# A change to a kernel

A Trainium2 kernel in raw Bass. Each change is traced through the code before it is run; then its result is given, and at the end why.

## The inputs

From the reference program:

~~~python
D_MODEL = 1024
BATCH = 1
SEQ = 256
DEPTH = 1
HEAD_DIM = 64
DIL_PAIRS = ((128, 1), (512, 4), (2048, 16))
DIL_HEADS_PER_GROUP = 4
DIL_HEADS = DIL_HEADS_PER_GROUP * len(DIL_PAIRS)
DIL_WIDTH = DIL_HEADS * HEAD_DIM
DIL_OUT_WIDTH = DIL_HEADS_PER_GROUP * HEAD_DIM
SWA_WINDOW = 128
SWA_Q_HEADS = 8
SWA_KV_HEADS = 2
SWA_Q_WIDTH = SWA_Q_HEADS * HEAD_DIM
SWA_KV_WIDTH = SWA_KV_HEADS * HEAD_DIM
ROPE_THETA = 500000.0
ROPE_DIM = HEAD_DIM // 4
D_FF = 4 * D_MODEL
BLOCK = 128
EPS = 1e-6
NEG = -1e30
IN_SIZES = (DIL_WIDTH, DIL_WIDTH, DIL_WIDTH, SWA_Q_WIDTH, SWA_KV_WIDTH, SWA_KV_WIDTH, D_MODEL, D_MODEL)
IN_WIDTH = sum(IN_SIZES)
DEPTH_2 = 2
MIX_WIDTH = D_MODEL
DIFF_WIDTH = MIX_WIDTH // 2
DIFF_HEADS = DIFF_WIDTH // (2 * HEAD_DIM)
SWA_WIDTH = MIX_WIDTH - DIFF_WIDTH
SWA_Q_HEADS_2 = SWA_WIDTH // HEAD_DIM
SWA_GROUP = SWA_Q_HEADS_2 // SWA_KV_HEADS
WINDOW = 128
D_FF_2 = ((8 * D_MODEL // 3 + 127) // 128) * 128
ROPE_THETA_2 = 10000.0
LN_EPS = 1e-5
def setup_inputs(seed=0):
    out = dict(first_inputs(seed))
    for name, value in second_inputs(seed + 1).items():
        if name != "x":
            out[name + "_2"] = value
    return out
def setup_inputs(seed=0):
    import zlib
    import numpy as np
    out = dict(_drawn_inputs(seed))
    spreads = {}
    factors = {'ln1_g': 8.0,
     'q_norm_a': 8.0,
     'k_norm_a': 8.0,
     'q_norm_b': 8.0,
     'k_norm_b': 8.0,
     'sinks': 64.0,
     'ln2_g': 9.488,
     'diff_lambda_2': 2.891,
     'diff_subln_g_2': 8.0,
     'swa_sink_2': 64.0}
    for name, (base, spread) in spreads.items():
        noise = np.random.default_rng([zlib.crc32(name.encode()), seed]).standard_normal(out[name].shape)
        drawn = base * np.exp(spread * noise) if base else spread * noise
        out[name] = __import__('jax').numpy.asarray(drawn.astype(out[name].dtype))
    for name, factor in factors.items():
        out[name] = (out[name] * factor).astype(out[name].dtype)
    return out
~~~

## The kernel

This version passes the check below. Parts that the changes do not touch are left out, as marked.

~~~python
import math
from contextlib import ExitStack
import numpy as np
import concourse.bass as bass
from concourse import mybir
P = 128
TOK = 256
TT = TOK // P
DM = 1024
KD = DM // P
HD = 64
N1 = 5120
# ... lines 13 to 18 left out
DK2, DV2, SQ2, SK2, SV2 = 512, 1024, 1536, 2048, 2176
# ... lines 20 to 28 left out
ROPES = ROPE1 + ROPE2
# ... lines 30 to 35 left out
BW = 512
# ... lines 37 to 45 left out
FFN_S = FF2 // FFN_H
P_SQ, P_SKV, P_DQ, P_DK, P_DV, P_ALL = 0, 2, 3, 5, 7, 9
# ... lines 48 to 51 left out
L_PROJ = 3 * FFN_S
L_WOUT = L_PROJ + P_ALL
L_FFN2 = L_WOUT + 4
L_UNITS = L_FFN2 + 3 * FFN_S
U_ALL = U_LAYER + LAYERS * L_UNITS
UNITS = 16
XT1 = 4
QK1_TILES, QK2_TILES = 17, 13
QK1_BANKS, QK2_BANKS = 9, 7
# ... lines 61 to 70 stand in the diff
def mlp_down(s):
    return U_MLP + (4 * s + 4 if s < MLP_S - 1 else 4 * s + 2)
def ffn_up(s):
    return 3 * s - 1 if s else 0
def ffn_down(s):
    return 3 * s + 4 if s < FFN_S - 1 else 3 * s + 2
FIRST_RING, RING = (0, 1, 2, 3, 4), (2, 3, 5, 6, 0, 1)
SLOT_OF = [FIRST_RING[u % 5] if u < U_MLP else RING[(u - U_MLP) % 6] for u in range(U_ALL)]
def earlier(u):
    return max((v for v in range(u) if SLOT_OF[v] == SLOT_OF[u]), default=None)
# ... lines 81 to 91 left out
def build(nc, x, positions, ln1_g, w_in, q_norm_a, k_norm_a, q_norm_b, k_norm_b, sinks, w_branch_a,
# ... lines 93 to 109 left out
    with ctx:
        def sb(name, shape, dt=F32, at=None):
            if at is None:
                return ctx.enter_context(nc.sbuf_tensor(name, shape, dt))
            return nc.alloc_sbuf_tensor_at(name, shape, dt, offset=at)
        def sem(name):
            return ctx.enter_context(nc.semaphore(name))
        KB = 1024
# ... lines 118 to 120 left out
        at_ln, at_rope = at_xres + 40 * KB, at_xres + 48 * KB
# ... lines 122 to 127 left out
        raw = [sb(f"raw{j}", [P, UB], at=a) for j, a in enumerate(raw_at)]
        wlo = [sb(f"wlo{j}", [P, UB], F32R, at=a) for j, a in enumerate(raw_at)]
        whi = [sb(f"whi{j}", [P, UB], F32R, at=a) for j, a in enumerate(hi_at)]
        xres = sb("xres", [P, TT, DM], at=at_xres)
        xt_hi = sb("xt_hi", [P, KD, TOK], F32R, at=at_xt)
        xt_lo = sb("xt_lo", [P, KD, TOK], F32R, at=at_xt + 8 * KB)
        ht_hi = [sb(f"ht_hi{j}", [P, BW // P, TOK], F32R, at=a) for j, a in enumerate((at_ht, at_spare))]
        ht_lo = [sb(f"ht_lo{j}", [P, BW // P, TOK], F32R, at=a + 4 * KB) for j, a in enumerate((at_ht, at_spare))]
        ln_g = sb("ln_g", [P, DM], at=at_ln)
        ln_b = sb("ln_b", [P, DM], at=at_ln + 4 * KB)
        rope = sb("rope", [P, 4, 8 * ROPE2], at=at_rope)
        gates = sb("gates", [P, TT, 2 * DM], at=at_gates)
        proj1 = sb("proj1", [P, TT, QKV1], at=at_att)
        qkt1 = sb("qkt1", [P, QK1_TILES, TOK], at=at_att + 24 * KB)
        ebuf1 = [sb(f"ebuf1_{j}", [P, 3 * TOK], at=at_att + (41 + 3 * j) * KB) for j in range(3)]
        ptb1 = [sb(f"ptb1_{j}", [P, 3 * TOK], at=at_att + (50 + 3 * j) * KB) for j in range(2)]
        square1 = sb("square1", [P, 2 * DIL_W], at=at_att + 56 * KB)
        normed = sb("normed", [P, TT, DM], at=at_att)
        hid_a = sb("hid_a", [P, TT, BW], at=at_att + 8 * KB)
        hid_b = sb("hid_b", [P, TT, BW], at=at_att + 12 * KB)
        proj2 = sb("proj2", [P, TT, N2], at=at_att)
# ... lines 149 to 154 stand in the diff
        ot_lo = sb("ot_lo", [P, KD, TOK], F32R, at=at_spare)
        where = [little_at]
        def little(name, shape, dt=F32):
            at = where[0]
            where[0] += -(-math.prod(shape[1:]) * (2 if dt == BF16 else 4) // 32) * 32
            assert where[0] <= at_xres
            return sb(name, shape, dt, at)
        mask = little("mask", [P, 6, TOK], BF16)
        ident = little("ident", [P, P])
        dist = little("dist", [P, P], I32)
        dist4 = little("dist4", [P, 2, P], I32)
        gain = little("gain", [P, 4, HD])
        pos_i = little("pos_i", [P, 2, TT], I32)
        pos_f = little("pos_f", [P, 2, TT])
        inv = little("inv", [P, ROPES])
        ang = little("ang", [P, TT, ROPES])
        turns = little("turns", [P, TT, ROPES])
        part = little("part", [P, TT, ROPES])
        cosb = little("cosb", [P, TT, ROPES])
        sinb = little("sinb", [P, TT, ROPES])
        half = little("half", [P, 24])
        ssum = little("ssum", [P, 24])
        rstd = little("rstd", [P, 24])
        stats = little("stats", [P, TT, 2, 6])
        mv = little("mv", [P, TT, 2])
        lrs = little("lrs", [P, TT])
        top = little("top", [P, 4, 2])
        ntop = little("ntop", [P, 4, 2])
        nsink = little("nsink", [P, 4, 2])
        scratch = little("scratch", [P, 1])
        esink = little("esink", [P, 4, 2])
        den = little("den", [P, 4, 2])
        rden = little("rden", [P, 4, 2])
        sink1 = little("sink1", [P, 8])
        sink2 = little("sink2", [P, LAYERS, 8])
        neg_sink2 = little("neg_sink2", [P, LAYERS, 8])
        dlam = little("dlam", [P, LAYERS, 4, HD])
        dprod = little("dprod", [P, LAYERS, 2, HD])
# ... lines 193 to 199 stand in the diff
        drs = little("drs", [P, TT * 4])
        mixed = proj1[:, :, DM:2 * DM]
        mix_b = proj1[:, :, 2 * DM:3 * DM]
        ps = ctx.enter_context(nc.psum_tensor("ps", [P, 8, BW], F32))
        loaded = [sem(f"loaded{j}") for j in range(len(raw))]
        hi_done = sem("hi_done")
        lo_done = sem("lo_done")
# ... lines 207 to 237 left out
        pt_out = sem("pt_out")
        o_ready = sem("o_ready")
        o_out = sem("o_out")
# ... lines 241 to 245 left out
        o_act = sem("o_act")
        drs_ready = sem("drs_ready")
# ... lines 248 to 259 left out
        def load(sp, u, dst, src):
            if EARLIER[u] is not None:
# ... lines 262 to 270 left out
        def load_ffn_in(sp, u, w, s):
            for j in range(2):
                if EARLIER[u + j] is not None:
# ... lines 274 to 277 left out
                                 ).then_inc(loaded[SLOT_OF[u + j]], 16)
        def load_window_rows(sp, u, l, col):
            if EARLIER[u] is not None:
                sp.wait_ge(used, EARLIER[u] + 1)
            for r in range(KV):
                row = BW + r * 4 * HD
                sp.dma_start(rows_of(u)[r * HD:(r + 1) * HD, :, :],
# ... lines 285 to 296 stand in the diff
                if s == 2:
                    load_ln(sp, n, l, 2 * f)
            load_rows(sp, u + ffn_down(FFN_S - 1), wo[FFN_S - 1])
        block = ctx.enter_context(nc.Block())
        @block.sync
        def _(sp):
            for t in range(TT):
# ... lines 304 to 321 left out
            for j in range(2):
                load_rows(sp, mlp_down(MLP_S - 1) + j, w_down_r[MLP_S - 1, :, 2 * j:2 * j + 2, :])
            for l in range(LAYERS):
                u, n = U_LAYER + L_UNITS * l, XT1 * (l + 1)
                load_ffn(sp, u, 0, l, n)
                load_strip(sp, u + L_PROJ + P_SQ, w_in2_r[l], SQ2)
# ... lines 328 to 334 stand in the diff
                for h in range(2):
                    load(sp, u + L_WOUT + 2 + h, rows_of(u + L_WOUT + 2 + h), w_out2_r[l][:, 0:4, h * BW:(h + 1) * BW])
                load_ffn(sp, u + L_FFN2, 1, l, n + 3)
            for t in range(TT):
                for h in range(2):
                    cols = slice(h * BW, (h + 1) * BW)
# ... lines 341 to 343 left out
        def split_hi(act, u):
            j = SLOT_OF[u]
            act.wait_ge(loaded[j], 32 * TURN[u])
            act.activation(whi[j][:, :], raw[j][:, :], ACT.Copy).then_inc(hi_done, 1)
        def split_lo(dve, u):
            j = SLOT_OF[u]
            dve.wait_ge(hi_done, u + 1)
            dve.tensor_tensor(wlo[j][:, :], raw[j][:, :], whi[j][:, :].bitcast(F32), ALU.subtract).then_inc(lo_done, 1)
# ... lines 352 to 372 left out
        def _(pool):
# ... lines 374 to 395 left out
            for kind in range(5):
                pool.affine_select(out=mask[:, kind, P:TOK], in_=mask[:, kind, P:TOK], compare_op=ALU.is_ge,
# ... lines 398 to 410 left out
            for l in range(LAYERS):
                q = 3 * l
                norm_pool(pool, q)
                for j in range(HALF):
                    pool.wait_ge(o_act, UNITS * l + HALF + j + 1)
                    rsqrt(pool, drs[:, j:j + 1], dss[:, j:j + 1], 1.0 / (2 * HD), EPS2, drs_ready)
# ... lines 417 to 428 left out
        def xt_bank(banks, t, b, m):
            return ps[:, banks[2 * t + b], 0:m * P].rearrange("p (k n) -> p k n", k=m)
        def xt_act(act, n, tiles=KD, toks=range(TT), banks=XT_BANKS):
            for t in toks:
                for b in range(2):
                    m = min(4, tiles - 4 * b)
                    act.wait_ge(xt_tr, 4 * n + 2 * t + b + 1)
                    act.activation(xt_hi[:, 4 * b:4 * b + m, t * P:(t + 1) * P], xt_bank(banks, t, b, m),
                                   ACT.Copy).then_inc(xt_hi_done, 1)
        def paired(ap, heads):
            return ap.rearrange("p (g r d) -> p r g d", r=KV, d=HD)[:, heads // 4]
        def read_strip(act, done, parts, banks, func=ACT.Copy, scale=1.0):
            act.wait_ge(used, done)
            for t in range(TT):
                for col, width, dst in parts:
                    src, d = ps[:, banks[t], col:col + width], dst(t)
# ... lines 445 to 448 left out
        def read_proj1(act, s):
# ... lines 450 to 454 left out
            elif c < KB1 < c + BW:
# ... lines 456 to 462 left out
        def read_qk(act, events, bank0, banks):
            for e in events:
                m = min(2, QK1_TILES - 2 * e)
                act.wait_ge(qk_tr, e + 1)
                act.activation(qkt1[:, 2 * e:2 * e + m, :],
                               ps[:, bank0 + e % banks, 0:m * TOK].rearrange("p (k n) -> p k n", k=m),
                               ACT.Copy).then_inc(qk_out, 1)
        def set_of(u):
            b = 2 + 2 * (u % 2)
            return ps[:, b:b + 2, :].rearrange("p b n -> p (b n)")
        def width_of(u):
            return (DIL_G if u < HALF else KV) * P * (u % TT + 1)
        def exps(act, u):
            act.wait_ge(top_ready, u + 1)
            i, e = u % 4, ebuf1[u % 3]
            if u < HALF:
                w = width_of(u)
                act.activation(e[:, 0:w], e[:, 0:w], ACT.Exp, bias=ntop[:, i, 0:1],
                               accum_out=den[:, i, 0:1]).then_inc(e_ready, 1)
                return
            w = width_of(u) // KV
            for r in range(KV):
                o = act.activation(e[:, r * w:(r + 1) * w], e[:, r * w:(r + 1) * w], ACT.Exp,
                                   bias=ntop[:, i, r:r + 1], accum_out=den[:, i, r:r + 1])
            o.then_inc(e_ready, 1)
            g = (u - HALF) // TT
# ... lines 489 to 492 left out
        def read_pt(act, u):
            w = width_of(u)
            act.wait_ge(pt_ready, u + 1)
            if u >= 2:
                act.wait_ge(o_ready, u - 1)
            act.activation(ptb1[u % 2][:, 0:w], set_of(u)[:, 0:w], ACT.Copy).then_inc(pt_out, 1)
        def window_unit(f):
            return f // TT, f % TT
        def diff_unit(f):
            return (f - HALF) % 4, (f - HALF) // 4
        def layer_set(f):
            b = 2 + 2 * (SET_TURNS.index(f) % 2)
            return ps[:, b:b + 2, :]
        def layer_exps(act, l, f):
            act.wait_ge(top_ready, UNITS * (l + 1) + f + 1)
            i, e = f % 4, ebuf2[f % 3]
            for r in range(KV):
                if f < HALF:
                    n, src = TOK + 1, e[:, r, 0:TOK + 1]
                else:
                    n, src = TOK, layer_set(f)[:, r, 0:TOK]
# ... lines 514 to 529 stand in the diff
            act.activation(qkt2[:, tile:tile + m, :], ps[:, bank, 0:m * TOK].rearrange("p (k n) -> p k n", k=m),
                           ACT.Copy).then_inc(qk_out, 1)
        def read_window_v(act, l, t):
            act.wait_ge(rope_read, 8 * l + 3 + t)
            act.activation(proj2[:, t, SV2:SV2 + KV * HD], ps[:, 6 + t, KV * HD:2 * KV * HD], ACT.Copy).then_inc(v_read, 1)
        def read_diff_v(act, l, u, t):
            if t == 0:
                act.wait_ge(dv_tile, l + 1)
            else:
                act.wait_ge(used, u + L_PROJ + P_ALL)
            act.activation(proj2[:, t, DV2:DV2 + BW], ps[:, t, :], ACT.Copy).then_inc(v_read, 1)
        def heads_act(act, n, t):
            act.wait_ge(xt_tr, 4 * n + 2 * t + 2)
            act.activation(ot_hi[:, 0:4, t * P:(t + 1) * P], ps[:, 2 + t, :].rearrange("p (k n) -> p k n", k=4),
                           ACT.Copy).then_inc(xt_hi_done, 2)
        def head_square(act, i):
# ... lines 546 to 549 left out
            act.activation(square1[:, 0:heads * HD], proj1[:, i % 2, col:col + heads * HD], ACT.Square).then_inc(head_sq, 1)
        def rms_act(act, i, toks=range(TT)):
            for t in toks:
                if i > 0:
                    act.wait_ge(res_ready, t + 1)
                act.activation(normed[:, t, :], xres[:, t, :], ACT.Square,
                               accum_out=mv[:, t, 1:2]).then_inc(rms_sum, 1)
        def hidden_act(act, g, u, par, ffn, early=None, toks=range(TT)):
            w = FFN_H if ffn else BW
            for t in toks:
                if early is not None and t == 0:
# ... lines 561 to 563 left out
                act.activation(hid_a[:, t, 0:w], ps[:, 2 * par + t, 0:w], ACT.Silu if ffn else ACT.Relu).then_inc(hid_act, 1)
        def ht_act(act, g, par, ffn, toks=range(TT)):
            k = (FFN_H if ffn else BW) // P
            for t in toks:
                act.wait_ge(hid_tr, 2 * g + t + 1)
                act.activation(ht_hi[par][:, 0:k, t * P:(t + 1) * P], ps[:, 2 * par + t, 0:k * P].rearrange("p (k n) -> p k n", k=k),
                               ACT.Copy).then_inc(ht_hi_done, 1)
        def ffn_act(act, u, g, f, after):
            def chunk(s):
                hidden_act(act, g + s, u + ffn_up(s) + 1, s % 2, True)
                split_hi(act, u + ffn_down(s))
                ht_act(act, g + s, s % 2, True)
            act.activation(scratch[:, :], ident[:, 0:1], ACT.Silu)
            for s in range(FFN_S - 1):
                if s > 0:
                    chunk(s - 1)
                for j in range(2):
                    split_hi(act, u + ffn_up(s + 1) + j)
            chunk(FFN_S - 2)
            e = FFN_S - 1
            split_hi(act, u + ffn_down(e))
            for v in after[:1]:
                split_hi(act, v)
            hidden_act(act, g + e, u + ffn_up(e) + 1, e % 2, True, f + 1, (0,))
            for v in after[1:]:
                split_hi(act, v)
# ... lines 590 to 593 left out
        def _(act):
# ... lines 595 to 597 left out
            split_hi(act, 0)
            xt_act(act, 0, toks=(0,))
            split_hi(act, 1)
            xt_act(act, 0, toks=(1,))
            for s in range(S1_SOLID):
                if s > 0:
                    read_proj1(act, s - 1)
                for j in range(2):
                    split_hi(act, 2 * s + 2 + j)
                if s == 2:
                    act.wait_ge(ang_ready, 1)
                    act.activation(sinb[:, :, :], ang[:, :, :], ACT.Sin)
                    act.activation(cosb[:, :, :], part[:, :, :], ACT.Sin).then_inc(trig_ready, 1)
# ... lines 611 to 619 left out
            for i in range(UNITS + 2):
# ... lines 621 to 630 left out
                if i in STEP_SPLITS:
                    split_hi(act, STEP_SPLITS[i])
            xt_act(act, 1, 6)
            split_hi(act, U_WOUT1)
            split_hi(act, U_WOUT1 + 1)
            xt_act(act, 2, toks=(0,))
            split_hi(act, U_WOUT1 + 2)
            xt_act(act, 2, toks=(1,))
            split_hi(act, U_WOUT1 + 3)
            split_hi(act, mlp_up(0))
            split_hi(act, mlp_up(0) + 1)
# ... lines 642 to 645 left out
            for s in range(MLP_S):
                if s > 0:
                    hidden_act(act, s - 1, mlp_up(s - 1) + 1, 1 - s % 2, False)
                    split_hi(act, mlp_down(s - 1))
                    ht_act(act, s - 1, 1 - s % 2, False)
                    split_hi(act, mlp_down(s - 1) + 1)
                if s < MLP_S - 1:
                    for j in range(2):
                        split_hi(act, mlp_up(s + 1) + j)
            e = MLP_S - 1
            hidden_act(act, e, mlp_up(e) + 1, e % 2, False)
            split_hi(act, mlp_down(e))
            ht_act(act, e, e % 2, False)
            split_hi(act, mlp_down(e) + 1)
            for j in range(2):
                split_hi(act, U_LAYER + j)
            xt_act(act, XT1)
            for l in range(LAYERS):
                u, g, n = U_LAYER + L_UNITS * l, MLP_S + 2 * FFN_S * l, XT1 * (l + 1)
                ffn_act(act, u, g, 2 * l, (u + L_PROJ, u + L_PROJ + 1))
                xt_act(act, n + 1, toks=(0,))
                split_hi(act, u + L_PROJ + 2)
                xt_act(act, n + 1, toks=(1,))
                for v in (3, 4, 5):
                    split_hi(act, u + L_PROJ + v)
                act.activation(scratch[:, :], ident[:, 0:1], ACT.Exp)
                for e in range(2):
                    layer_read_qk(act, l, e, 2 + e, 8 + 2 * e, 2)
                for t in range(TT):
# ... lines 675 to 688 stand in the diff
                    if i < UNITS:
                        layer_exps(act, l, i)
# ... lines 691 to 701 stand in the diff
                ffn_act(act, u + L_FFN2, g + FFN_S, 2 * l + 1, () if last else (u + L_UNITS, u + L_UNITS + 1))
                if not last:
                    xt_act(act, n + 4)
        def xt_dve(dve, n, tiles=KD, toks=range(TT), banks=XT_BANKS):
            for t in toks:
                for b in range(2):
                    m = min(4, tiles - 4 * b)
# ... lines 709 to 712 left out
        def maxima(dve, u):
# ... lines 714 to 717 left out
            if u < HALF:
                w = width_of(u)
                n = w // DIL_G
                dve.tensor_tensor_reduce(e[:, 0:w].rearrange("p (g n) -> p g n", g=DIL_G),
                                         s[:, 0:w].rearrange("p (g n) -> p g n", g=DIL_G),
                                         mask[:, 0:DIL_G, TOK - n:TOK], SCALE, -3e38, ALU.add, ALU.max, top[:, i, 0:1])
# ... lines 724 to 726 left out
            g, w = (u - HALF) // TT, width_of(u) // KV
            dve.tensor_scalar(nsink[:, i, :], sink1[:, g:8:4], -1.0, None, ALU.mult)
            for r in range(KV):
                dve.tensor_tensor_reduce(e[:, r * w:(r + 1) * w], s[:, r * BW:r * BW + w], mask[:, 3, TOK - w:TOK],
# ... lines 731 to 733 left out
        def reciprocals(dve, u):
            i = u % 4
            if u < HALF:
# ... lines 737 to 739 left out
            dve.wait_ge(esink_ready, u - HALF + 1)
# ... lines 741 to 743 left out
        def read_out(dve, u):
            dve.wait_ge(o_ready, u + 1)
            o, qt = ps[:, 6 + u % 2, :], u % TT
            if u < HALF:
                cols = [u // TT * HD]
            else:
                cols = [OA_W + (4 * r + (u - HALF) // TT) * HD for r in range(KV)]
# ... lines 751 to 753 left out
            m.then_inc(o_out, 1)
        def rotate_out(dve, l, part, t, bank, ready):
            heads = 2 if part == P_SKV else 8
            col = {P_SQ: SQ2, P_SKV: SK2, P_DQ: 0, P_DK: DK2}[part]
            x = ps[:, bank, 0:heads * HD].rearrange("p (h d) -> p h d", d=HD)
            c, s = (z[:, 0 if part in (P_SQ, P_DQ) else 1, t:t + 1, :].to_broadcast([P, heads, HD]) for z in (cos2, sin2))
            t1, t2 = (rope[:, 2 * j:2 * j + 2, :].rearrange("p j n -> p (j n)")[:, 0:heads * HD] for j in range(2))
# ... lines 761 to 765 left out
            dst = proj2[:, t, col:col + heads * HD]
            if part == P_SQ:
# ... lines 768 to 783 left out
        def layer_max(dve, l, f):
# ... lines 785 to 787 left out
            if f < HALF:
                g, t = window_unit(f)
                dve.tensor_copy(e[:, :, TOK:TOK + 1], sink2[:, l, g:8:4].unsqueeze(2))
                dve.wait_ge(s_ready, b + f + 1)
                for r in range(KV):
                    dve.tensor_tensor_reduce(e[:, r, 0:TOK], s[:, r, 0:TOK], mask[:, 4 + t, :],
# ... lines 794 to 799 left out
            dve.tensor_reduce(ntop[:, i, :], s[:, :, 0:TOK], AX.X, ALU.max, negate=True).then_inc(top_ready, 1)
        def layer_probs(dve, l, f):
# ... lines 802 to 805 left out
            if f >= HALF:
                dve.tensor_tensor(rden[:, i, 1:2], rden[:, i, 1:2], lam[:, l:l + 1], ALU.mult)
                dve.drain()
            m = dve.tensor_scalar(e[:, 1, 0:TOK], e[:, 1, 0:TOK], rden[:, i, 1:2], None, ALU.mult)
            if f < HALF:
                m = dve.tensor_scalar(e[:, 0, 0:TOK], e[:, 0, 0:TOK], rden[:, i, 0:1], None, ALU.mult)
            else:
                dve.drain()
                m = dve.scalar_tensor_tensor(e[:, 0, 0:TOK], e[:, 0, 0:TOK], rden[:, i, 0:1], e[:, 1, 0:TOK],
                                             ALU.mult, ALU.subtract)
            m.then_inc(a_ready, 1)
        def layer_out_dve(dve, l, f):
            dve.wait_ge(o_act, UNITS * l + f + 1)
            if f < HALF:
                g, t = window_unit(f)
                tok = slice(t * P, (t + 1) * P)
# ... lines 822 to 834 stand in the diff
                m.then_inc(xt_src, 2)
        def heads_dve(dve, n, t):
            tok = slice(t * P, (t + 1) * P)
            dve.wait_ge(xt_hi_done, 4 * n + 2 * t + 2)
            dve.tensor_tensor(ot_lo[:, 0:4, tok], ps[:, 2 + t, :].rearrange("p (k n) -> p k n", k=4),
                              ot_hi[:, 0:4, tok].bitcast(F32), ALU.subtract).then_inc(xt_lo_done, 2)
# ... lines 841 to 845 left out
        def norm_heads(dve, i):
# ... lines 847 to 861 left out
            tmp = [rope[:, j, 0:heads * ROPE1].rearrange("p (h d) -> p h d", d=ROPE1) for j in range(4)]
# ... lines 863 to 872 left out
        def hidden_dve(dve, g, par, ffn, toks=range(TT)):
            w = FFN_H if ffn else BW
            for t in toks:
                dve.wait_ge(hid_act, 2 * g + t + 1)
                other = ps[:, 2 * par + t, w:2 * w] if ffn else hid_a[:, t, 0:w]
                dve.tensor_tensor(hid_b[:, t, 0:w], hid_a[:, t, 0:w], other, ALU.mult).then_inc(hid_ready, 1)
        def ht_dve(dve, g, par, ffn, toks=range(TT)):
            k = (FFN_H if ffn else BW) // P
            for t in toks:
                tok = slice(t * P, (t + 1) * P)
                dve.wait_ge(ht_hi_done, 2 * g + t + 1)
                dve.tensor_tensor(ht_lo[par][:, 0:k, tok], ps[:, 2 * par + t, 0:k * P].rearrange("p (k n) -> p k n", k=k),
                                  ht_hi[par][:, 0:k, tok].bitcast(F32), ALU.subtract).then_inc(ht_lo_done, 1)
        def ffn_dve(dve, u, g, after):
            def chunk(s):
                hidden_dve(dve, g + s, s % 2, True)
                split_lo(dve, u + ffn_down(s))
                ht_dve(dve, g + s, s % 2, True)
            for s in range(FFN_S - 1):
                if s > 0:
                    chunk(s - 1)
                for j in range(2):
                    split_lo(dve, u + ffn_up(s + 1) + j)
            chunk(FFN_S - 2)
            e = FFN_S - 1
            split_lo(dve, u + ffn_down(e))
            for v in after[:1]:
                split_lo(dve, v)
            hidden_dve(dve, g + e, e % 2, True, (0,))
            for v in after[1:]:
                split_lo(dve, v)
# ... lines 904 to 906 left out
        def norm_dve(dve, q, n, y, u, ffn, last=False):
            def add(t, h):
                xs, src = xres[:, t, h * BW:(h + 1) * BW], ps[:, 4 + 2 * t + h if ffn else 4 * h + t, :]
                if t == h == 1:
                    dve.wait_ge(used, u + 1)
                elif t == 1 and not ffn:
# ... lines 913 to 953 left out
        def angles(dve):
# ... lines 955 to 971 left out
            dve.scalar_tensor_tensor(part[:, :, :], ang[:, :, :], -1.0, ang[:, :, :], ALU.mult, ALU.min)
            dve.drain()
            dve.tensor_scalar(part[:, :, :], part[:, :, :], math.pi / 2, None, ALU.add).then_inc(ang_ready, 1)
# ... lines 975 to 995 left out
        def _(dve):
            rms_dve(dve, 0)
            split_lo(dve, 0)
            xt_dve(dve, 0, toks=(0,))
            split_lo(dve, 1)
            xt_dve(dve, 0, toks=(1,))
            for s in range(S1_SOLID):
                for j in range(2):
                    split_lo(dve, 2 * s + 2 + j)
# ... lines 1005 to 1019 left out
            for i in range(UNITS + 2):
# ... lines 1021 to 1032 left out
                if i in STEP_SPLITS:
                    split_lo(dve, STEP_SPLITS[i])
# ... lines 1035 to 1038 left out
            for t in range(TT):
                dve.tensor_tensor(mixed[:, t, :], ps[:, 2 * t:2 * t + 2, :].rearrange("p b n -> p (b n)"),
                                  gates[:, t, 0:DM], ALU.mult)
            split_lo(dve, U_WOUT1)
            for t in range(TT):
                if t == 0:
                    dve.wait_ge(branch_tile0, 1)
                else:
                    split_lo(dve, U_WOUT1 + 1)
                    xt_dve(dve, 2, toks=(0,))
                    dve.wait_ge(used, U_BRANCH + 3)
                dve.tensor_tensor(mix_b[:, t, :], ps[:, 4 + 2 * t:6 + 2 * t, :].rearrange("p b n -> p (b n)"),
# ... lines 1051 to 1053 left out
            split_lo(dve, U_WOUT1 + 2)
            xt_dve(dve, 2, toks=(1,))
            split_lo(dve, U_WOUT1 + 3)
            for j in range(2):
                split_lo(dve, mlp_up(0) + j)
            for h in range(2):
                for t in range(TT):
# ... lines 1061 to 1065 left out
                    m = dve.tensor_tensor(xres[:, t, cols], xres[:, t, cols], ps[:, 2 * h + t, :], ALU.add)
# ... lines 1067 to 1074 left out
            for s in range(MLP_S):
                if s > 0:
                    hidden_dve(dve, s - 1, 1 - s % 2, False)
                    split_lo(dve, mlp_down(s - 1))
                    ht_dve(dve, s - 1, 1 - s % 2, False)
                    split_lo(dve, mlp_down(s - 1) + 1)
                if s < MLP_S - 1:
                    for j in range(2):
                        split_lo(dve, mlp_up(s + 1) + j)
            e = MLP_S - 1
            hidden_dve(dve, e, e % 2, False)
            split_lo(dve, mlp_down(e))
            ht_dve(dve, e, e % 2, False)
            split_lo(dve, mlp_down(e) + 1)
            for j in range(2):
                split_lo(dve, U_LAYER + j)
            for t in range(TT):
                for h in range(2):
# ... lines 1093 to 1097 left out
                    dve.tensor_tensor(xres[:, t, cols], xres[:, t, cols], ps[:, 4 + 2 * t + h, :],
                                      ALU.add).then_inc(xt_src, 1)
            xt_dve(dve, XT1)
            for l in range(LAYERS):
                u, g, n, q = U_LAYER + L_UNITS * l, MLP_S + 2 * FFN_S * l, XT1 * (l + 1), 3 * l
                y, last = 4 + 8 * l, l == LAYERS - 1
                ffn_dve(dve, u, g, (u + L_PROJ, u + L_PROJ + 1))
                norm_dve(dve, q, n + 1, y, u + L_PROJ - 1, True)
                split_lo(dve, u + L_PROJ + 2)
                rotate_out(dve, l, P_SQ, 0, 0, (rope_tile, 4 * l + 1))
                split_lo(dve, u + L_PROJ + 3)
                rotate_out(dve, l, P_SQ, 1, 1, (used, u + L_PROJ + P_SKV))
                split_lo(dve, u + L_PROJ + 4)
                rotate_out(dve, l, P_SKV, 0, 6, (rope_tile, 4 * l + 2))
# ... lines 1112 to 1135 stand in the diff
                norm_dve(dve, q + 2, n + 4, y + 5, u + L_UNITS - 1, True, last)
        def block_of(w, u, b, width=BW):
            return w[SLOT_OF[u]][:, b * width:(b + 1) * width]
        def tile_mm(pe, hi, lo, k, u, b, t, bank, start, stop, width=BW):
            o, tok = ps[:, bank, 0:width], slice(t * P, (t + 1) * P)
            pe.matmul(o, hi[:, k, tok], block_of(whi, u, b, width), start=start, stop=False)
            pe.matmul(o, hi[:, k, tok], block_of(wlo, u, b, width), start=False, stop=False)
# ... lines 1143 to 1152 left out
        def strip(pe, u, banks, width=BW, between=None, at=2):
            for k in range(KD):
                strip_block(pe, u, k, banks, width)
                if between is not None and k == at:
# ... lines 1157 to 1159 left out
        def xt_half_pe(pe, n, t, b, src, tiles=KD, banks=XT_BANKS):
            pe.wait_ge(xt_src, 4 * n + 2 * t + b + 1)
            for i, k in enumerate(range(4 * b, min(4 * b + 4, tiles))):
                m = pe.transpose(ps[:, banks[2 * t + b], i * P:(i + 1) * P], src[:, t, k * P:(k + 1) * P], ident[:, :])
            m.then_inc(xt_tr, 1)
        def first_tile(pe, n, u, t, bank, before_last=None):
            o, tok = ps[:, bank, :], slice(t * P, (t + 1) * P)
# ... lines 1167 to 1173 left out
            for k in range(KD):
                if k % 4 == 0:
                    pe.wait_ge(xt_lo_done, 4 * n + 2 * t + k // 4 + 1)
                if k == 4 and before_last is not None:
# ... lines 1178 to 1182 left out
        def first_strip(pe, n, src, u, turned=1, banks=XT_BANKS, tile=None):
# ... lines 1184 to 1186 left out
            if tile is not None:
# ... lines 1188 to 1202 left out
        def qk_pe(pe, events, bank0, banks):
            for e in events:
                if e >= banks:
                    pe.wait_ge(qk_out, e - banks + 1)
                for i in range(min(2, QK1_TILES - 2 * e)):
                    for t in range(TT):
                        m = pe.transpose(ps[:, bank0 + e % banks, (2 * i + t) * P:(2 * i + t + 1) * P],
# ... lines 1210 to 1214 left out
        def scores(pe, u):
            if u >= 2:
                pe.wait_ge(pt_out, u - 1)
            s, qt = set_of(u), u % TT
            n = P * (qt + 1)
            if u < HALF:
                h = u // TT
                parts = [(h % 2, 2 * g + h // 2, 6 + 2 * g + h // 2) for g in range(DIL_G)]
            else:
                parts = [(r, 12 + (u - HALF) // TT, 16) for r in range(KV)]
# ... lines 1225 to 1236 left out
        def outputs(pe, u):
            pe.wait_ge(pt_out, u + 1)
            if u >= 2:
                pe.wait_ge(o_out, u - 1)
            o, pt, nk = ps[:, 6 + u % 2, :], ptb1[u % 2], u % TT + 1
            if u < HALF:
# ... lines 1243 to 1248 left out
            for dst, terms in rows:
                for i, (j, v) in enumerate(terms):
                    m = pe.matmul(dst, pt[:, j * P:(j + 1) * P], v, start=i == 0, stop=i == len(terms) - 1)
            m.then_inc(o_ready, 1)
        def layer_turn_qk(pe, l, what, tile, tiles, col, heads):
# ... lines 1254 to 1257 left out
            for i in range(tiles):
                bank, c = 2 + 2 * (turn % 2) + i // 2, 2 * (i % 2)
                for t in range(TT):
                    m = pe.transpose(ps[:, bank, (c + t) * P:(c + t + 1) * P],
                                     proj2[:, t, col + i * P:col + (i + 1) * P], ident[:, :])
                if i % 2 == 1 or i == tiles - 1:
                    m.then_inc(qk_tr, 1)
        def layer_scores(pe, l, f):
            b, qk, before = UNITS * (l + 1), QK1_BANKS + QK2_BANKS * l, SET_TURNS[SET_TURNS.index(f) - 2]
            if f in (0, 1):
                pe.wait_ge(qk_out, qk + 3)
            elif before == "dq":
                pe.wait_ge(qk_out, qk + 5)
            elif before == "dk":
                pe.wait_ge(qk_out, qk + 7)
            else:
                pe.wait_ge(e_ready if before >= HALF else top_ready, b + before + 1)
            if f == HALF:
                pe.wait_ge(qk_out, qk + 7)
            if f < HALF:
# ... lines 1278 to 1282 left out
            for r in range(KV):
                rows = slice(r * HD, (r + 1) * HD)
                m = pe.matmul(layer_set(f)[:, r, 0:TOK], qkt2[rows, q, t * P:(t + 1) * P], qkt2[rows, k, :],
                              start=True, stop=True)
            m.then_inc(s_ready, 1)
        def layer_turn_probs(pe, l, f):
            pe.wait_ge(a_ready, UNITS * l + f + 1)
            if f == 0:
                pe.wait_ge(v_read, 4 * l + 1)
            else:
                pe.wait_ge(pt_out, UNITS * (l + 1) + f)
            for r in range(KV if f < HALF else 1):
                for k in range(TT):
                    c = (r * TT + k) * P
                    m = pe.transpose(ps[:, 6, c:c + P], ebuf2[f % 3][:, r, k * P:(k + 1) * P], ident[:, :])
# ... lines 1298 to 1310 stand in the diff
                        c = (r * TT + k) * P
                        m = pe.matmul(ps[r * HD:(r + 1) * HD, 7, 0:P], proj2[:, k, SV2 + r * HD:SV2 + (r + 1) * HD],
# ... lines 1313 to 1326 stand in the diff
                pe.wait_ge(rope_read, 8 * l + (1, 5, 7)[part] + t)
            if t == 0 and k % 4 == 0:
                pe.wait_ge(lo_done, v + k // 4 + 1)
            m = tile_mm(pe, xt_hi, xt_lo, k, v + k // 4, k % 4, t, t, k == 0, k == KD - 1)
            if t == 1 and k % 4 == 3:
                m.then_inc(used, 1)
            if t == 0 and k == KD - 1:
                m.then_inc(dv_tile if part == 2 else rope_tile, 1)
        def wout_piece(pe, l, v, h, k0, t, k, start):
            if k0 == 4 and t == k == 0:
                pe.wait_ge(o_out, UNITS * (l + 1) + HALF)
                if h == 1:
                    pe.wait_ge(e_ready, UNITS * (l + 2))
            if k0 == 4 and h == k == 0:
                pe.wait_ge(v_read, 4 * l + 3 + t)
            if t == k == 0:
                pe.wait_ge(lo_done, v + 1)
            m = tile_mm(pe, ot_hi, ot_lo, k0 + k, v, k, t, 4 * h + t, start and k == 0, not start and k == 3)
            if t == 1 and k == 3:
                m.then_inc(used, 1)
            return m
        def heads_pe(pe, n, t, l):
            pe.wait_ge(xt_src, 4 * n + 2 * t + 2)
            pe.wait_ge(e_ready, UNITS * (l + 2) - 1)
            for k in range(4):
                m = pe.transpose(ps[:, 2 + t, k * P:(k + 1) * P], proj2[:, t, k * P:(k + 1) * P], ident[:, :])
            m.then_inc(xt_tr, 2)
        def hid_tile_pe(pe, g, par, t, ffn):
            pe.wait_ge(hid_ready, 2 * g + t + 1)
            for k in range((FFN_H if ffn else BW) // P):
                m = pe.transpose(ps[:, 2 * par + t, k * P:(k + 1) * P], hid_b[:, t, k * P:(k + 1) * P], ident[:, :])
# ... lines 1358 to 1373 left out
        def down(pe, units, g, par, first=False, between=None):
            pe.wait_ge(ht_lo_done, 2 * g + 2)
            for i, u in enumerate(units):
                if i == 1 and between is not None:
# ... lines 1378 to 1384 left out
        def ffn_pe(pe, u, g, f, n, late=None, banks=XT_BANKS):
# ... lines 1386 to 1405 left out
            before, end = u + ffn_down(e - 1), u + ffn_down(e)
            pe.wait_ge(lo_done, before + 1)
            pe.wait_ge(ht_lo_done, 2 * (g + e - 1) + 2)
            for t in range(TT):
                for k in range(2):
                    for h in range(2):
                        m = down_tile(pe, before, k, h, t, False, False, k, 1 - par)
# ... lines 1413 to 1418 left out
                for h in range(2):
                    for k in range(2):
                        if t == h == k == 1 and late is not None:
# ... lines 1422 to 1425 left out
        def _(pe):
# ... lines 1427 to 1438 left out
            for i in range(UNITS + 2):
                if i == 0:
                    pe.wait_ge(qk_out, 6)
                if i == UNITS // 2:
                    pe.wait_ge(roped, 4)
                    pe.wait_ge(o_out, i - 2)
# ... lines 1445 to 1505 left out
            for l in range(LAYERS):
                u, g, n = U_LAYER + L_UNITS * l, MLP_S + 2 * FFN_S * l, XT1 * (l + 1)
                ffn_pe(pe, u, g, 2 * l, n, lambda: xt_half_pe(pe, n + 1, 0, 0, xres))
                first_strip(pe, n + 1, xres, u + L_PROJ, tile=rope_tile)
                v = u + L_PROJ + P_SKV
# ... lines 1511 to 1516 left out
                while p < FILL_BEFORE:
# ... lines 1518 to 1522 left out
                    p += 1
                for i, n_fill in enumerate(FILL):
                    if i < UNITS:
                        layer_scores(pe, l, i)
                    for _ in range(n_fill // 2):
                        strip_piece(pe, l, u, p)
# ... lines 1529 to 1536 stand in the diff
                        layer_turn_qk(pe, l, "dk", 4, 4, DK2, 8)
# ... lines 1538 to 1549 stand in the diff
                        for k in range(4):
                            if t == h == 1 and k == 3:
                                xt_half_pe(pe, n + 3, 0, 0, xres, KD, XT_BANKS_MIX)
                            m = wout_piece(pe, l, w + 2 + h, h, 0, t, k, False)
                        if t == 0:
                            m.then_inc(y_done, 1)
                            if h == 0:
                                heads_pe(pe, n + 2, 1, l)
                ffn_pe(pe, u + L_FFN2, g + FFN_S, 2 * l + 1, n + 3,
# ... lines 1559 to 1563 left out
def kernel(**inputs):
# ... lines 1565 to 1572 left out
    args.append(nc.dram_tensor("out_0_dram", (1, TOK, DM), F32, kind="ExternalOutput").ap())
# ... lines 1574 to 1576 left out
~~~

## The check

Each version is built for the chip and then run in the instruction-level simulator with its race detector on. The run must end, and the outputs must be finite and agree with the reference within bounds. A version can fail by a data race, a semaphore race, a deadlock, NaN or inf, wrong values, a read of memory that it has not written, or a refusal by the build. The simulator fills memory that was never written with NaN and refuses most reads of bytes that still belong to an earlier tile.

## Change 1, to the kernel above

~~~diff
--- before.py
+++ after.py
@@ -61,10 +61,11 @@
 HALF = UNITS // 2
 XT_BANKS, XT_BANKS_MIX = (4, 5, 6, 7), (6, 7, 2, 3)
 SET_TURNS = ("sq", "sk", 0, 1, 2, 3, "dq", 4, 5, 6, 7, "dk", 8, 9, 10, 11, 12, 13, 14, 15)
-FILL_BEFORE, FILL = 8, (4,) * 10 + (1,) * 8 + (0,)
+FILL_BEFORE, FILL = 8, (4,) * 6 + (2,) * 9 + (1, 1) + (2,) * 6
 STEPS = len(FILL)
-TURN_DQ, TURN_DK = 3, 7
-ATT_SPLITS = {1: 6, 3: 7, 5: 8, 7: 9, 9: 10, 11: 11, 13: 12}
+TURN_DQ, TURN_DK, VALUES_0, VALUES_1, FIRST_OUT, HEADS_0 = 3, 7, 10, 14, 15, 21
+ATT_HI = {0: 6, 2: 7, 4: 8, 7: 9, 12: 10, 16: 11, 18: 12, 20: 13}
+ATT_LO = {1: 6, 3: 7, 5: 8, 9: 9, 17: 10, 18: 11, 20: 12, 21: 13}
 ATT_ROPES = {0: (P_DQ, 0), 2: (P_DQ, 1), 4: (P_DK, 0), 6: (P_DK, 1)}
 def mlp_up(s):
     return U_MLP + (4 * s - 2 if s else 0)
@@ -149,6 +150,7 @@
         qkt2 = sb("qkt2", [P, QK2_TILES, TOK], at=at_att + 18 * KB)
         ebuf2 = [sb(f"ebuf2_{j}", [P, 2, TOK + 8], at=at_att + 31 * KB + 2112 * j) for j in range(3)]
         ptb2 = [sb(f"ptb2_{j}", [P, 2 * TOK], at=at_att + (38 + 2 * j) * KB) for j in range(2)]
+        maps = sb("maps", [P, HALF, TOK], at=at_ln)
         cos2 = sb("cos2", [P, 2, TT, HD], at=at_att + 42 * KB)
         sin2 = sb("sin2", [P, 2, TT, HD], at=at_att + 43 * KB)
         ot_hi = sb("ot_hi", [P, KD, TOK], F32R, at=at_ht)
@@ -193,7 +195,6 @@
         dsum = little("dsum", [P, LAYERS, 2])
         dexp = little("dexp", [P, LAYERS, 2])
         lam = little("lam", [P, LAYERS])
-        second = little("second", [P, 2 * HD])
         one_lam = little("one_lam", [P, LAYERS, 2])
         subg = little("subg", [P, LAYERS, 2 * HD])
         dss = little("dss", [P, TT * 4])
@@ -285,12 +286,16 @@
                              w_out_2[l, row:row + 4 * HD, col:col + BW].rearrange("(g d) n -> d g n", d=HD)
                              ).then_inc(loaded[SLOT_OF[u]], 16)
         def load_ln(sp, n, l, j):
+            if j == 1:
+                sp.wait_ge(o_ready, UNITS * (l + 2))
             sp.wait_ge(xt_src, 4 * n + 4)
             sp.dma_start(ln_g[:, :], ln_g_2[l, j, :].partition_broadcast(P)).then_inc(g_loaded, 16)
             sp.dma_start(ln_b[:, :], ln_b_2[l, j, :].partition_broadcast(P)).then_inc(g_loaded, 16)
         def load_ffn(sp, u, f, l, n):
             wi, wo = ffn_in_r[f][l], ffn_out_r[f][l]
             for s in range(FFN_S):
+                if f == s == 1:
+                    load_ln(sp, n - 2, l, 1)
                 load_ffn_in(sp, u + ffn_up(s), wi, s)
                 if s > 0:
                     load_rows(sp, u + ffn_down(s - 1), wo[s - 1])
@@ -328,7 +333,6 @@
                 load(sp, u + L_PROJ + P_SKV, rows_of(u + L_PROJ + P_SKV, KD), w_in2_r[l][:, :, SK2:SK2 + 2 * KV * HD])
                 load_strip(sp, u + L_PROJ + P_DQ, w_in2_r[l], 0)
                 load_strip(sp, u + L_PROJ + P_DK, w_in2_r[l], DK2)
-                load_ln(sp, n + 1, l, 1)
                 load_strip(sp, u + L_PROJ + P_DV, w_in2_r[l], DV2)
                 for h in range(2):
                     load_window_rows(sp, u + L_WOUT + h, l, h * BW)
@@ -514,16 +518,24 @@
                 m = act.activation(e[:, r, 0:n], src, ACT.Exp, bias=ntop[:, i, r:r + 1], accum_out=den[:, i, r:r + 1])
             m.then_inc(e_ready, 1)
         def layer_read_pt(act, l, f):
-            w = (2 if f < HALF else 1) * TOK
             act.wait_ge(pt_ready, UNITS * (l + 1) + f + 1)
-            act.activation(ptb2[f % 2][:, 0:w], ps[:, 6, 0:w], ACT.Copy).then_inc(pt_out, 1)
+            if f < HALF:
+                act.activation(ptb2[f % 2][:, :], ps[:, 6, :], ACT.Copy).then_inc(pt_out, 1)
+            else:
+                act.activation(maps[:, f - HALF, :], ps[:, 6, 0:TOK], ACT.Copy).then_inc(pt_out, 1)
+        def out_bank(f):
+            return 6 if f in (11, 13, 15) else 7
+        def out_of_step(i):
+            if 3 <= i < HALF + 3:
+                return i - 3
+            return HALF + i - FIRST_OUT if i >= FIRST_OUT else None
         def layer_out_act(act, l, f):
             act.wait_ge(o_ready, UNITS * (l + 1) + f + 1)
             if f < HALF:
                 g, t = window_unit(f)
                 m = act.activation(ot_hi[:, 4 + g, t * P:(t + 1) * P], ps[:, 7, 0:P], ACT.Copy)
             else:
-                m = act.activation(second[:, :], ps[:, 7, 0:P], ACT.Square, accum_out=dss[:, f - HALF:f - HALF + 1])
+                m = act.activation(rope[:, f % 4, 0:2 * HD], ps[:, out_bank(f), 0:P], ACT.Square, accum_out=dss[:, f - HALF:f - HALF + 1])
             m.then_inc(o_act, 1)
         def layer_read_qk(act, l, e, bank, tile, m):
             act.wait_ge(qk_tr, QK1_BANKS + QK2_BANKS * l + e + 1)
@@ -675,14 +687,16 @@
                     read_window_v(act, l, t)
                 layer_read_qk(act, l, 2, 4, 12, 1)
                 for i in range(STEPS):
-                    if i == 8:
+                    if i == VALUES_0:
                         read_diff_v(act, l, u, 0)
-                    if i == 10:
+                    if i == VALUES_1:
                         read_diff_v(act, l, u, 1)
+                    if i == HEADS_0 + 1:
+                        heads_act(act, n + 2, 0)
                     if 0 <= i - 2 < UNITS:
                         layer_read_pt(act, l, i - 2)
-                    if 0 <= i - 3 < UNITS:
-                        layer_out_act(act, l, i - 3)
+                    if out_of_step(i) is not None:
+                        layer_out_act(act, l, out_of_step(i))
                     if i == TURN_DQ + 1:
                         for e in range(2):
                             layer_read_qk(act, l, 3 + e, 2 + 2 * (SET_TURNS.index("dq") % 2) + e, 2 * e, 2)
@@ -691,11 +705,9 @@
                     if i == TURN_DK:
                         for e in range(2):
                             layer_read_qk(act, l, 5 + e, 2 + 2 * (SET_TURNS.index("dk") % 2) + e, 4 + 2 * e, 2)
-                    if i in ATT_SPLITS:
-                        split_hi(act, u + L_PROJ + ATT_SPLITS[i])
-                heads_act(act, n + 2, 0)
-                for v in (u + L_FFN2, u + L_FFN2 + 1):
-                    split_hi(act, v)
+                    if i in ATT_HI:
+                        split_hi(act, u + L_PROJ + ATT_HI[i])
+                split_hi(act, u + L_FFN2 + 1)
                 heads_act(act, n + 2, 1)
                 xt_act(act, n + 3, banks=XT_BANKS_MIX)
                 last = l == LAYERS - 1
@@ -822,13 +834,13 @@
                 m = dve.tensor_tensor(ot_lo[:, 4 + g, tok], ps[:, 7, 0:P], ot_hi[:, 4 + g, tok].bitcast(F32), ALU.subtract)
             else:
                 h, t = diff_unit(f)
-                m = dve.tensor_copy(proj2[:, t, h * 2 * HD:(h + 1) * 2 * HD], ps[:, 7, 0:P])
+                m = dve.tensor_copy(proj2[:, t, h * 2 * HD:(h + 1) * 2 * HD], ps[:, out_bank(f), 0:P])
             m.then_inc(o_out, 1)
         def sub_norm(dve, l, f):
             h, t = diff_unit(f)
             v = proj2[:, t, h * 2 * HD:(h + 1) * 2 * HD]
             dve.wait_ge(drs_ready, HALF * l + f - HALF + 1)
-            if f == UNITS - 1:
+            if f >= UNITS - 2:
                 dve.drain()
             m = dve.scalar_tensor_tensor(v, v, drs[:, f - HALF:f - HALF + 1], subg[:, l, :], ALU.mult, ALU.mult)
             if h == 3:
@@ -1112,24 +1124,23 @@
                 rotate_out(dve, l, P_SKV, 1, 7, (used, u + L_PROJ + P_DQ))
                 split_lo(dve, u + L_PROJ + 5)
                 for i in range(STEPS + 2):
+                    if i == HEADS_0 + 1:
+                        heads_dve(dve, n + 2, 0)
                     if i < UNITS:
                         layer_max(dve, l, i)
                     if 0 <= i - 1 < UNITS:
                         layer_probs(dve, l, i - 1)
-                    if 0 <= i - 3 < UNITS:
-                        layer_out_dve(dve, l, i - 3)
-                    if HALF <= i - 5 < UNITS:
-                        sub_norm(dve, l, i - 5)
+                    if i < STEPS and out_of_step(i) is not None:
+                        layer_out_dve(dve, l, out_of_step(i))
+                    if i >= FIRST_OUT + 2:
+                        sub_norm(dve, l, out_of_step(i - 2))
                     if i in ATT_ROPES:
                         part, t = ATT_ROPES[i]
                         rotate_out(dve, l, part, t, t, (rope_tile, 4 * l + (3 if part == P_DQ else 4)) if t == 0 else
                                    (used, u + L_PROJ + part + 2))
-                    if i in ATT_SPLITS:
-                        split_lo(dve, u + L_PROJ + ATT_SPLITS[i])
-                    if i == STEPS - 1:
-                        heads_dve(dve, n + 2, 0)
-                for v in (u + L_FFN2, u + L_FFN2 + 1):
-                    split_lo(dve, v)
+                    if i in ATT_LO:
+                        split_lo(dve, u + L_PROJ + ATT_LO[i])
+                split_lo(dve, u + L_FFN2 + 1)
                 heads_dve(dve, n + 2, 1)
                 norm_dve(dve, q + 1, n + 3, y + 3, u + L_FFN2 - 1, False)
                 ffn_dve(dve, u + L_FFN2, g + FFN_S, () if last else (u + L_UNITS, u + L_UNITS + 1))
@@ -1298,13 +1309,16 @@
             m.then_inc(pt_ready, 1)
         def layer_outputs(pe, l, f):
             pe.wait_ge(pt_out, UNITS * (l + 1) + f + 1)
+            before = max((d for d in range(f) if out_bank(d) == out_bank(f)), default=None)
             if f == 0:
                 pe.wait_ge(v_read, 4 * l + 2)
+            elif before is None:
+                pe.wait_ge(pt_out, UNITS * (l + 2))
             else:
-                pe.wait_ge(o_out, UNITS * (l + 1) + f)
+                pe.wait_ge(o_out, UNITS * (l + 1) + before + 1)
             if f == HALF:
                 pe.wait_ge(v_read, 4 * l + 4)
-            pt = ptb2[f % 2]
+            pt = ptb2[f % 2] if f < HALF else maps[:, f - HALF, :]
             for k in range(TT):
                 if f < HALF:
                     for r in range(KV):
@@ -1313,14 +1327,14 @@
                                       pt[:, c:c + P], start=k == 0, stop=k == TT - 1)
                 else:
                     h = diff_unit(f)[0]
-                    m = pe.matmul(ps[:, 7, 0:P], pt[:, k * P:(k + 1) * P], proj2[:, k, DV2 + h * 2 * HD:DV2 + (h + 1) * 2 * HD],
+                    m = pe.matmul(ps[:, out_bank(f), 0:P], pt[:, k * P:(k + 1) * P], proj2[:, k, DV2 + h * 2 * HD:DV2 + (h + 1) * 2 * HD],
                                   start=k == 0, stop=k == TT - 1)
             m.then_inc(o_ready, 1)
         def strip_piece(pe, l, u, p):
-            part = min(p // 16, 3)
+            part = p // 16
             t, k = (p % 16) // 8, p % 8
             if part == 3:
-                wout_piece(pe, l, u + L_WOUT, 0, 4, k // 4, k % 4, True)
+                wout_piece(pe, l, u + L_WOUT + t, t, 4, k // 4, k % 4, True)
                 return
             v = u + L_PROJ + (P_DQ, P_DK, P_DV)[part]
             if k == 0:
@@ -1529,8 +1543,8 @@
                         p += 1
                     if 0 <= i - 2 < UNITS:
                         layer_turn_probs(pe, l, i - 2)
-                    if 0 <= i - 3 < UNITS:
-                        layer_outputs(pe, l, i - 3)
+                    if out_of_step(i) is not None:
+                        layer_outputs(pe, l, out_of_step(i))
                     if i == TURN_DQ:
                         layer_turn_qk(pe, l, "dq", 0, 4, 0, 6)
                     if i == TURN_DK:
@@ -1538,12 +1552,9 @@
                     for _ in range(n_fill - n_fill // 2):
                         strip_piece(pe, l, u, p)
                         p += 1
-                    if i == STEPS - 2:
+                    if i == HEADS_0:
                         heads_pe(pe, n + 2, 0, l)
                 w = u + L_WOUT
-                for t in range(TT):
-                    for k in range(4):
-                        wout_piece(pe, l, w + 1, 1, 4, t, k, True)
                 for t in range(TT):
                     pe.wait_ge(xt_lo_done, 4 * (n + 2) + 2 * t + 2)
                     for h in range(2):
~~~

### Trace

1. The hunks in order.
   - Constants: `FILL`, the step names, and `ATT_HI`/`ATT_LO` in place of `ATT_SPLITS`.
   - `maps` is added at `at_ln`.
   - `second` is removed.
   - `load_ln(…, 1)` moves into `load_ffn` and waits on `o_ready`.
   - `layer_read_pt` writes `maps` for f >= 8. `out_bank` and `out_of_step` are added, and Square now writes into `rope`.
   - The ACT, DVE and PE step loops are rescheduled.
   - `sub_norm` drains for f >= 14.
   - `layer_outputs` takes new waits and banks 6/7.
   - `strip_piece` now covers both output halves, and the trailing half-1 loop is removed.

2. Piece count. `FILL` has 6+9+2+6 = 23 entries, so STEPS = 23, and its sum is 24+18+2+12 = 56. With 8 before, p runs 0..63, so `p // 16` is 0..3. Part 3 passes `v = L_WOUT + t, h = t`: p 48..55 is half 0 and p 56..63 is half 1, eight pieces each, token tiles 0 then 1. The removed loop issued the same eight calls. `used` still rises in unit order, at p=55 and then p=63.

3. Progress by step: 32 pieces are done after step 5, 40 after step 9, 48 after step 13, 50 after 14, 52 after 16, 56 after 18 and 64 after 22. `dv_tile` fires at p=39 (step 9) and ACT reads at VALUES_0 = 10. Unit 8 is used at p=47 (step 13) and ACT reads tile 1 at step 14. Both waits point to earlier PE steps.

4. Does a wout piece overwrite a live bank? p=48 (step 14) writes bank 0 after `v_read >= 4l+3`. p=52 (step 17) writes bank 1 after 4l+4. p=56 (step 19) writes bank 4 after `e_ready >= UNITS*(l+2)`. f=15 is at index 19 of `SET_TURNS`, so its scores are in banks 4 and 5, and its exps are the last reader. p=48 also waits for o_out = 16(l+1)+8, so all window outputs are in `ot_hi/ot_lo`. Closed.

5. Splits. `ATT_HI` and `ATT_LO` each list units 6..13 ascending; 13 is L_WOUT+4 = L_FFN2, and `L_FFN2 + 1` follows alone. `hi_done` counts stay in unit order. Loads wait on the unit six earlier: unit 13 waits for unit 7, used at p=43 (step 11), while its hi split is at step 20. Unit 10 has hi at 12 and lo at 17, and PE first needs it at step 19. Unit 9 has lo at 9 and is needed at 14. Units 7 and 8 have lo at 3 and 5 and are needed at 6 and 8. Unit 6 has lo at 1 and is needed at step 3. No cycle is seen.

6. `maps` is 8*256*4 = 8192 bytes from `at_xres + 40 KB` to 48 KB, exactly `ln_g` plus `ln_b`, ending where `rope` begins. Can ACT write it while norm q still reads the gains? ACT writes at step 10 after `pt_ready`, which follows `a_ready` from DVE, which ran `norm_dve(q)` earlier. Can the j=1 load overwrite maps too early? The DMA waits `o_ready >= UNITS*(l+2)`, the sixteenth output of the layer, and every maps read precedes it. Its other wait uses n-2 with n+3 passed, which is n+1 as before. Closed.

7. Does the SP queue stall on that wait in a cycle? It sits before `ffn_up(1)` = unit 2 of FFN2. All WOUT units and FFN2 units 0 and 1 are issued earlier, and attention needs nothing later. The gain loads still go j = 0, 1, 2, so `g_loaded` totals keep their meaning.

8. Outputs. `out_of_step` gives 0..7 at steps 3..10, nothing at 11..14, and 8..15 at 15..22. f=11 is the first in bank 6 and waits `pt_out = UNITS*(l+2)`; the last probability transpose is at PE step 17 and f=11 is at step 18. f=12 waits on output 10, f=13 on 11, f=14 on 12, f=15 on 13. DVE increments `o_out` only after waiting `o_act`, so both readers have left the bank. For f < 8 `ptb2` keeps its turns, and each f >= 8 has its own maps row, so the delay overwrites nothing. Since f=8 waits `v_read` 4l+4, its values are in place.

9. Does delaying outputs remove an order that `ebuf2` needed? For f >= 8 the writer is ACT exps(f), after ACT's read_pt(f-3) on the prior step waited `pt_ready`. DVE's writes follow `e_ready`. The order stands without the DVE output waits.

10. Same-engine read after write in `sub_norm`, two steps after the copy: the Trainium skill's Vector page says the DRAIN after an op is not enough for visibility. sub_norm(11) at step 20 follows DVE's wait for o_act of 13, whose matmul waited for o_out of 11. The same chain holds for 10 (through 12), 12 (through 14) and 13 (through 15). For 9, output 10 had waited on it before output 11; for 8, output 9 had. Units 14 and 15 have no such later output, and the condition `f >= UNITS - 2` drains exactly those.

11. Square scratch: `rope[:, f % 4, 0:128]` needs 128 columns; the row must hold a 4-head half of 64-wide heads, 256 columns for 8*ROPE2, so it fits. DVE last writes rope at step 6 in this phase. The next DVE rope use comes after DVE waited on the last `o_act`. The printed lines show no reader of the squares.

12. Heads. sub_norm(11) is h=3, t=0 at DVE step 20 and raises `xt_src` by 2. PE transposes at the end of step 21 into bank 2 after `e_ready` covers f=14, whose set (index 18) is banks 2 and 3. ACT and DVE take it at step 22. PE step 22 needs output 13 released, at DVE step 20, so no circle forms. sub_norm(15) at i=24 precedes heads tile 1. Bank 6 is next written by the mix transposes only after `xt_src` from the following norm, after DVE has read output 15.

13. Weighing: the riskiest access is the maps/ln aliasing, closed by the `o_ready` wait; next is bank 6 reuse, closed by the full `pt_out` wait. New operands are ordinary F32 SBUF and PSUM ones. The body of `norm_dve` and some waits of `layer_max` are left out. No fault is found, so the forecast is a pass.

Verdict before the run: it passes the check (chance of passing: 88 in 100).

### Result

The version passed the check. It also gave the right result on a Trainium2 chip.

## Why change 1 passed

A near version failed with a data race:

~~~text
RaceCondition: Single-core race (core 0)
READ(proj2_92) without proper synchronization with prior op WRITE(proj2_92) which is DVE instruction #601, but this READ is only synchronized with DVE instructions through #599.
Prior Instruction I-3364 : DVE TensorCopy wait:S[o_act]>=15 out=[dt.float32@proj2_92_set+2560:[[4608, 128], [1, 128]]] in=[dt.float32@ps_set+3584:[[4096, 128], [1, 128]]]  update:S[o_out]++1
[cut]
~~~

From that version to this one:

~~~diff
--- before.py
+++ after.py
@@ -841,5 +841,5 @@
             v = proj2[:, t, h * 2 * HD:(h + 1) * 2 * HD]
             dve.wait_ge(drs_ready, HALF * l + f - HALF + 1)
-            if f == UNITS - 1:
+            if f >= UNITS - 2:
                 dve.drain()
             m = dve.scalar_tensor_tensor(v, v, drs[:, f - HALF:f - HALF + 1], subg[:, l, :], ALU.mult, ALU.mult)
~~~

The place most likely to break is DVE re-reading its own `proj2` write. `layer_out_dve` copies head output f there, and `sub_norm(f)` scales it two steps later. The deciding rule, from the Trainium skill's Vector engine page, is that program order does not make a same-engine read after write safe. The message shows the checker enforcing it.

Before the change every output used bank 7, so the matmul of f+1 waited for `o_out` of f. DVE's next `o_act` wait therefore covered the copy, and only f=15 needed a drain.

Now `out_bank` alternates: output 15 (bank 6) waits for `o_out` of 13, and 14 (bank 7) waits for 12. At `sub_norm(14)`, i=23, output 15 implies copy 13 but not copy 14, and the `xt_hi_done` wait of `heads_dve` implies `sub_norm(11)`, issued right after that copy. Both stand before copy 14. In the near version `if f == UNITS - 1` skips the drain there.

The message fits. `wait:S[o_act]>=15` is l=0, f=14, and offset 2560 = 2304 + 2*128 is t=1, h=2 in rows of 4608 elements. The read is known only through #599, and the copy is #601. The message names the copy; the reader is likely the `scalar_tensor_tensor` of `sub_norm(14)`. `f >= UNITS - 2` drains before it. Units 8 to 13 are covered by later outputs whose matmuls waited on their copies or later ones.

The trace in hindsight. The forecast was right. Step 10 decided it: it followed the bank chains and found that units 14 and 15 have no later output that waited on their copies, exactly what the near version's race shows. Step 6 rested partly on the left-out body of `norm_dve` for the readers of the gains, and step 5 on the left-out part of the load code. The pass settles in the simulator the `maps` aliasing, bank 6 reuse and the moved `load_ln`; the chip run gave the right result as well.

To carry over. When a single output bank becomes two alternating banks, recheck each same-engine write and later read that relied on the old bank-release wait: the last two units, not only the last, may then need an explicit drain.
